# A change to a kernel

A Trainium2 kernel in raw Bass. Each change is traced through the code before it is run; then its result is given, and at the end why.

## The inputs

From the reference program:

~~~python
D_MODEL = 1024
BATCH = 1
SEQ = 512
DEPTH = 2
DEC_BATCH = 8
DEC_SEQ = 1
PAST_LEN = 4096
PAGE_SIZE = 128
CHUNK = 128
A_GROUPS = 4
D_A = D_MODEL // 2
A_GROUP_DIM = D_A // A_GROUPS
D_B = D_MODEL // 2
CONV_B_WIDTH = 3
D_C = D_MODEL // 2
CONV_C_WIDTH = 31
N_BRANCHES = 3
D_BR = D_MODEL // 2
D_IN = 2 * D_A + 3 * D_B + 2 * D_C + N_BRANCHES * D_MODEL
N_KEYS = 128
N_EXPERTS = N_KEYS * N_KEYS
PEER_HEADS = 8
PEER_TOPK = 16
D_KEY = 256
D_KEY_HALF = D_KEY // 2
PEER_BLOCK = 128
EPS = 1e-6
kernel_name = "gated_branch_chunkmlp_shortconv_conformer_peer_decode"
_drawn_inputs = setup_inputs
def setup_inputs(seed: int = 0) -> dict:
    key = jax.random.key(seed)
    ks = jax.random.split(key, 30)
    f32 = jnp.float32
    nrm = lambda k, shape, s: jax.random.normal(k, shape, f32) * s
    return {
        "x_prompt": nrm(ks[0], (BATCH, SEQ, D_MODEL), 1.0),
        "x_sample": nrm(ks[1], (DEC_BATCH, DEC_SEQ, D_MODEL), 1.0),
        "c_prompt": nrm(ks[2], (BATCH, D_MODEL), 1.0),
        "c_sample": nrm(ks[3], (DEC_BATCH, D_MODEL), 1.0),
        "state_conv_b": nrm(ks[4], (DEPTH, DEC_BATCH, CONV_B_WIDTH - 1, D_B), 0.5),
        "state_conv_c": nrm(ks[5], (DEPTH, DEC_BATCH, CONV_C_WIDTH - 1, D_C), 0.5),
        "norm_g": 1.0 + nrm(ks[6], (DEPTH, 2, D_MODEL), 0.1),
        "final_g": 1.0 + nrm(ks[7], (D_MODEL,), 0.1),
        "ada_w": nrm(ks[8], (DEPTH, D_MODEL, 6 * D_MODEL), 0.5 * D_MODEL ** -0.5),
        "ada_b": nrm(ks[9], (DEPTH, 6 * D_MODEL), 0.05),
        "w_in": nrm(ks[10], (DEPTH, D_MODEL, D_IN), D_MODEL ** -0.5),
        "ln_a_g": 1.0 + nrm(ks[11], (DEPTH, D_A), 0.1),
        "ln_a_b": nrm(ks[12], (DEPTH, D_A), 0.1),
        "w_spatial": nrm(ks[13], (DEPTH, A_GROUPS, CHUNK, CHUNK), CHUNK ** -0.5),
        "b_spatial": 1.0 + nrm(ks[14], (DEPTH, A_GROUPS, CHUNK), 0.1),
        "conv_b_w": nrm(ks[15], (DEPTH, CONV_B_WIDTH, D_B), CONV_B_WIDTH ** -0.5),
        "conv_c_w": nrm(ks[16], (DEPTH, CONV_C_WIDTH, D_C), CONV_C_WIDTH ** -0.5),
        "conv_c_b": nrm(ks[17], (DEPTH, D_C), 0.1),
        "ln_c_g": 1.0 + nrm(ks[18], (DEPTH, D_C), 0.1),
        "ln_c_b": nrm(ks[19], (DEPTH, D_C), 0.1),
        "w_branch": nrm(ks[20], (DEPTH, N_BRANCHES, D_BR, D_MODEL), D_BR ** -0.5),
        "w_out": nrm(ks[21], (DEPTH, D_MODEL, D_MODEL), D_MODEL ** -0.5),
        "peer_w_query": nrm(ks[22], (DEPTH, D_MODEL, PEER_HEADS * D_KEY), D_MODEL ** -0.5),
        "peer_sub_keys": nrm(ks[23], (DEPTH, PEER_HEADS, 2, N_KEYS, D_KEY_HALF), D_KEY_HALF ** -0.5),
        "peer_u": nrm(ks[24], (DEPTH, N_EXPERTS, D_MODEL), D_MODEL ** -0.5),
        "peer_v": nrm(ks[25], (DEPTH, N_EXPERTS, D_MODEL), PEER_HEADS ** -0.5),
    }
def setup_inputs(seed=0):
    import zlib
    import numpy as np
    out = dict(_drawn_inputs(seed))
    spreads = {}
    factors = {'b_spatial': 2.833, 'ln_c_g': 2.865, 'ln_c_b': 3.403}
    for name, (base, spread) in spreads.items():
        noise = np.random.default_rng([zlib.crc32(name.encode()), seed]).standard_normal(out[name].shape)
        drawn = base * np.exp(spread * noise) if base else spread * noise
        out[name] = __import__('jax').numpy.asarray(drawn.astype(out[name].dtype))
    for name, factor in factors.items():
        out[name] = (out[name] * factor).astype(out[name].dtype)
    return out
~~~

## The kernel

This version passes the check below. Parts that the changes do not touch are left out, as marked.

~~~python
from contextlib import ExitStack
import concourse.bass as bass
from concourse import mybir
F32 = mybir.dt.float32
F32R = mybir.dt.float32r
U32 = mybir.dt.uint32
ALU = mybir.AluOpType
ACT = mybir.ActivationFunctionType
AX_X = mybir.AxisListType.X
P = 128
D = 1024
KC = D // P
SEQ = 512
NS = 8
T = SEQ + NS
HT = T // 2
H1P = SEQ - HT
NC = 1 + NS
DEPTH = 2
BC = 4
WB, WC = 3, 31
# ... lines 22 to 27 left out
GT = T - ND
RT_TOK, RT_N = 98, 4
# ... lines 30 to 36 left out
ROWS = 5
NEG = -3.0e38
T_V, T_U, T_B, T_C, T_BB, T_BR, T_O, T_Q, T_EU, T_ED = 0, 4, 8, 16, 24, 28, 64, 72, 88, 216
# ... lines 40 to 44 left out
    i, s = divmod(p, MIX)
    return T_Q + 4 * i + s if s < 4 else T_EU + i
# ... lines 47 to 55 stand in the diff
    TILE_STEP |= {4 * BATCHES * _l + len(NEXT_STEPS) + n: (_l, w) for n, w in enumerate((GAP_1,) * 4 + OWN_STEPS[4:])}
assert len(OWN_STEPS) + len(NEXT_STEPS) == NMOD and sorted(TILE_STEP) == list(range(4 * FIRST_BATCHES, NMOD * DEPTH))
# ... lines 58 to 63 stand in the diff
def loads_at(l, w):
    return [g for g in RAW_TILES if TILE_STEP[g][0] == l and TILE_STEP.get(before(g)) == (l, w - 1)]
def loads_first(l):
    return [g for g in RAW_TILES if TILE_STEP[g][0] == l and (before(g) is None or TILE_STEP[before(g)][0] < l)]
def batches_at(l, w):
    return [g // 4 for g in tiles_at(l, w) if g % 4 == 3]
# ... lines 70 to 79 left out
def sq_sums_by(j, g):
    return sum(len(sq_groups(i)) for i in range(j)) + g + 1
def sq_adds_by(j, g):
    return sum(len(s) > 1 for i in range(j) for s in sq_groups(i)) + sum(len(s) > 1 for s in sq_groups(j)[0:g + 1])
# ... lines 84 to 108 left out
        self.eng, self.sem, self.n = eng, sem, 0
# ... lines 110 to 114 left out
    def link(self, ins):
        self.do(ins)
        self.settle()
# ... lines 118 to 123 left out
def build(nc, stream, x_t, c_t, final_g, ada_params, params, hist_b, hist_c, sub_keys,
# ... lines 125 to 131 left out
    with ExitStack() as ctx:
        def sb(stack, name, shape, dt=F32):
            return stack.enter_context(nc.sbuf_tensor(name, shape, dt))
        def sem(name):
            return ctx.enter_context(nc.semaphore(name))
        raw = sb(ctx, "raw", [P, 4, KC, P])
        w_hi = sb(ctx, "w_hi", [P, 4, KC, P], F32R)
        w_lo = sb(ctx, "w_lo", [P, 4, KC, P], F32R)
        a_hi = sb(ctx, "a_hi", [P, KC * T], F32R)
        a_lo = sb(ctx, "a_lo", [P, KC * T], F32R)
# ... lines 142 to 148 stand in the diff
        fin_g = sb(ctx, "fin_g", [P, KC])
        ident = sb(ctx, "ident", [P, P])
        ones = sb(ctx, "ones", [P, P])
        iota_f = sb(ctx, "iota_f", [P, P])
        eps_t = sb(ctx, "eps_t", [P, 1])
        root_of_one = sb(ctx, "root_of_one", [P, 1])
        own_row = sb(ctx, "own_row", [P, 1])
        base_v = sb(ctx, "base_v", [P, 1])
        tmp8 = sb(ctx, "tmp8", [P, NS])
        first = ExitStack()
        cond = sb(first, "cond", [P, KC, NC])
        iota_u = sb(first, "iota_u", [P, P], U32)
        own_row_u = sb(first, "own_row_u", [P, 1], U32)
        first.close()
        samples_c = ExitStack()
        prod_c = sb(samples_c, "prod_c", [P, NS, WC])
        samples_c.close()
# ... lines 166 to 174 stand in the diff
        mix_t = sb(taps, "mix_t", [P, SEQ])
        taps.close()
# ... lines 177 to 183 stand in the diff
        vs_t = sb(trunk, "vs_t", [P, BC, NS])
        ada_raw = sb(trunk, "ada_raw", [P, 2, KC, P])
        early = ExitStack()
        v_tok = sb(early, "v_tok", [P, 5, 512])
        cin = sb(early, "cin", [P, BC, WB - 1 + SEQ])
        cin_s = sb(early, "cin_s", [P, BC, NS, WB])
        prod_s = sb(early, "prod_s", [P, BC, NS, WB])
        fac = sb(early, "fac", [P, 2, T])
        early.close()
        ada_first = ExitStack()
        last_first = sb(ada_first, "last_first", [P, 4, KC, P])
        ada_first.close()
        late = ExitStack()
        sig = sb(late, "sig", [P, BC, T])
        y_hi = sb(late, "y_hi", [P, BC, T], F32R)
        y_lo = sb(late, "y_lo", [P, BC, T], F32R)
        late.close()
        trunk.close()
        peer = ExitStack()
        rows = sb(peer, "rows", [P, ROWS, D])
# ... lines 204 to 244 left out
        gs.close()
        down = ExitStack()
# ... lines 247 to 250 left out
        down.close()
        turned.close()
        third = ExitStack()
        hid_in2 = sb(third, "hid_in2", [P, 4, ND])
        gate_in2 = sb(third, "gate_in2", [P, GBN, 4 * GB])
        third.close()
        peer.close()
        pg = ctx.enter_context(nc.psum_tensor("pg", [P, 2, 2, 512], F32))
        pm = ctx.enter_context(nc.psum_tensor("pm", [P, 4, 512], F32))
# ... lines 260 to 262 left out
        ada_in = [sem("ada_in0"), sem("ada_in1")]
        gap_in = sem("gap_in")
        par_in = sem("par_in")
        keys_in = sem("keys_in")
# ... lines 267 to 272 stand in the diff
        hi_ready, lo_ready = sem("hi_ready"), sem("lo_ready")
        prod = sem("prod")
# ... lines 275 to 280 left out
        vt_prod, vt_ready, mix_prod, mix_free = (sem(n) for n in ("vt_prod", "vt_ready", "mix_prod", "mix_free"))
# ... lines 282 to 284 left out
        yhi_ready, y_ready = sem("yhi_ready"), sem("y_ready")
# ... lines 286 to 307 left out
        own_act, own_dve, own_pool = sem("own_act"), sem("own_dve"), sem("own_pool")
        def p_(name, rows=slice(0, P)):
            a, b = PAR[name]
            return par[rows, a:b]
        def act_chunk(t, k, h):
            return t[:, k * T + h * HT:k * T + (h + 1) * HT]
        def ring(hi, slot):
            return (w_hi if hi else w_lo)[:, slot]
        def gated_parts(g):
            if g % 2:
                return tuple(t[:, 0:4 * ND].rearrange("p (j t) -> p j t", j=4) for t in (a_hi, a_lo))
# ... lines 319 to 327 left out
        def samples(t):
            return t[:, :].rearrange("p (k t) -> p k t", k=KC)[:, :, SEQ:T]
# ... lines 330 to 332 left out
            hid_in01[:, z].rearrange("p j t -> p (j t)"), gate_in01[:, z].rearrange("p b x -> p (b x)"))]
        def square_of(j, n):
# ... lines 335 to 340 stand in the diff
            if b < FIRST_BATCHES:
                return pg[:, b // 2, b % 2]
            return pg[:, 1, 0] if in_gap(4 * b) else pm[:, 2 + b % 2]
        PARTS = ((0, 0, HT, 0, HT), (1, 0, H1P, HT, SEQ))
        block = ctx.enter_context(nc.Block())
        @block.sync
        def _(sp):
# ... lines 348 to 353 left out
            for b, n in enumerate(FIRST_ORDER):
# ... lines 355 to 361 left out
            for l in range(DEPTH):
                if l == 0:
                    sp.dma_start(fin_g[:, :], final_g).then_inc(fin_in, 16)
                    sp.wait_ge(ada_used, 4)
# ... lines 366 to 376 left out
                with sp.Fori(0, NBLK // 4) as i:
                    for s in range(4):
# ... lines 379 to 382 left out
                        sp.dma_start(hid_tok[:, bass.ds(i * 4 + s, 1), :].rearrange("p o t -> p (o t)"), hid[:, s, ND:T]).then_inc(hid_out[s], 16)
# ... lines 384 to 392 left out
        def _(pool):
            own = Steps(pool, own_pool)
            own.do(pool.memset(ident[:, :], 0.0))
# ... lines 396 to 401 left out
            own.do(pool.affine_select(out=ident[:, :], in_=ident[:, :], compare_op=ALU.not_equal, fill=1.0,
                                      base=0, pattern=[[-1, P]], channel_multiplier=1))
# ... lines 404 to 409 stand in the diff
                if l:
                    pool.wait_ge(x_upd, l * KC)
# ... lines 412 to 421 left out
                if l == 0:
                    pool.wait_ge(ada_used, 4 * FIRST_BATCHES)
# ... lines 424 to 439 left out
                pool.dma_start(hb_p[bass.ds(l, 1)].rearrange("o p c w -> p (o c) w"), cin[:, :, SEQ:SEQ + WB - 1]).then_inc(early_out, 16)
# ... lines 441 to 444 left out
                pool.dma_start(hc_p[bass.ds(l, 1)].rearrange("o p c w -> p (o c) w"), glu[:, :, SEQ:SEQ + WC - 1]).then_inc(late_out, 16)
# ... lines 446 to 448 left out
                pool.wait_ge(a_part, (l + 1) * (2 * KC))
# ... lines 450 to 484 left out
        def _(act):
            own = Steps(act, own_act)
            def split(l, q, k):
                s = k % 4
                act.wait_ge(raw_in[s], (l * RAW_PER_SLOT + q + (1 + k // 4)) * 16)
                act.copy(ring(True, s), raw[:, s]).then_inc(hi_ready, 1)
# ... lines 491 to 510 left out
                act.activation(root_of_one[:, 0:1], ones[:, 0:1], ACT.Sqrt)
            def ada_rows(b):
# ... lines 513 to 525 stand in the diff
            def ada_before(l, w):
                for g in loads_at(l, w):
                    act.wait_ge(ada_used, before(g) + 1)
# ... lines 529 to 532 left out
            def modulate(l, w):
                shift = 3 * KC * w
                nth = (l * 2 + w) * (KC + 1)
                def prompt(k, n):
                    act.wait_ge(nb_ready, nth + n)
                    act.activation(a_hi[:, k * T:k * T + SEQ], merged[:, k, 0:SEQ], ACT.Identity, bias=mod[:, shift + k, 0:1]
                                   ).then_inc(hi_of_nb, 1)
                def of_samples(n):
                    act.wait_ge(nb_ready, nth + n)
                    act.copy(samples(a_hi), merged[:, :, SEQ:T]).then_inc(hi_of_nb, 1)
                if l == 0 and w == 0:
                    act.wait_ge(mod_taken, FIRST_BATCHES)
# ... lines 545 to 547 left out
                    act.wait_ge(mod_taken, FIRST_BATCHES + 1)
# ... lines 549 to 555 left out
                for k in range(1, KC):
                    prompt(k, k + 2)
# ... lines 558 to 563 stand in the diff
                if l == 0:
                    act.wait_ge(x_in, 16)
# ... lines 566 to 584 left out
                modulate(l, 0)
                ada_after(l, GAP_1)
# ... lines 587 to 592 stand in the diff
                    if t < 4:
                        act.wait_ge(v_prod, l * 4 + (t + 1))
# ... lines 595 to 598 left out
                freed = loads_at(l, T_U)
                for k in range(4):
                    split(l, 1, k)
                    if freed and k % 2:
                        act.wait_ge(ada_used, before(freed[k // 2]) + 1)
# ... lines 604 to 606 left out
                act.sem_inc(v_std, 1)
                for c in range(BC):
# ... lines 609 to 614 stand in the diff
                for c in range(BC):
                    n = T_B + 2 * c
                    ada_before(l, n)
                    if c >= 2:
# ... lines 619 to 624 stand in the diff
                    act.wait_ge(prod, l * NM + (n + 2))
                    split(l, 1, 8 + 2 * c + 1)
                    ada_after(l, n + 1)
                for c in range(BC):
# ... lines 629 to 635 left out
                    if c == 0:
                        act.wait_ge(vt_prod, l + 1)
                        for g in range(BC):
                            own.do(act.copy(vs_t[:, g, :], pm[:, 0, g * P + P - NS:g * P + P]))
                        own.settle()
                        act.sem_inc(vt_ready, 1)
                    act.wait_ge(prod, l * NM + (n + 2))
                    split(l, 1, 16 + 2 * c + 1)
# ... lines 644 to 649 stand in the diff
                def merged_hi(ks):
                    for k in ks:
                        act.wait_ge(merged_ready, l * KC + (k + 1))
                        act.copy(a_hi[:, k * T:(k + 1) * T], merged[:, k, :]).then_inc(mhi_ready, 1)
                act.wait_ge(early_out, (l + 1) * (16 * (2 + BC)))
                act.wait_ge(src_ready, l * 3 + 2)
                for b in range(3):
                    for step in range(12):
                        n = T_BR + 12 * b + step
# ... lines 659 to 667 left out
                        else:
                            q = (step - 4) if step < 6 else step - 8
                            m = M_BR + 16 * b + (4 + 2 * q if q < 2 else 8 + 2 * q)
# ... lines 671 to 676 stand in the diff
                            act.wait_ge(src_ready, l * 3 + (b + 1))
                            own.link(act.copy(y_hi[:, :, :], ys[:, b, :, :]))
# ... lines 679 to 738 left out
                def split_m(m):
                    act.wait_ge(raw_in[m % 4], (l * RAW_PER_SLOT + (1 + m // 4)) * 16)
                    act.copy(ring(True, m % 4), raw[:, m % 4]).then_inc(hi_ready, 1)
# ... lines 742 to 831 left out
        def _(dve):
            own = Steps(dve, own_dve)
            tt = dve.tensor_tensor
            def split(l, m, s):
                dve.wait_ge(hi_ready, l * NT + m + 1)
                tt(ring(False, s), raw[:, s], ring(True, s).bitcast(F32), ALU.subtract).then_inc(lo_ready, 1)
# ... lines 838 to 849 left out
            def norm(l, w):
                at = 3 * KC * w
                nth = (l * 2 + w) * (KC + 1)
                def scaled(k):
                    dve.scalar_tensor_tensor(out=merged[:, k, 0:SEQ], in0=x[:, k, 0:SEQ], scalar=mod_scale[:, w, k, 0:1],
                                             in1=rstd[:, 0:SEQ], op0=ALU.mult, op1=ALU.mult).then_inc(nb_ready, 1)
                def low(k, n):
                    dve.wait_ge(hi_of_nb, nth + n)
                    dve.scalar_tensor_tensor(out=a_lo[:, k * T:k * T + SEQ], in0=merged[:, k, 0:SEQ], scalar=mod[:, at + k, 0:1],
                                             in1=a_hi[:, k * T:k * T + SEQ].bitcast(F32), op0=ALU.add, op1=ALU.subtract).then_inc(a_part, 1)
# ... lines 860 to 900 left out
            def add_square(l, base, n):
                dve.wait_ge(sq_ready, l * (2 * KC) + (base * KC + n + 1))
                group = next(g for g in sq_groups(l * 2 + base) if n in g)
                sum_ = square_of(l * 2 + base, group[0])
# ... lines 905 to 910 stand in the diff
                    n = FIRST_ORDER[b]
                dve.wait_ge(ada_prod, b + 1)
                own.link(tt(mod[:, 4 * n:4 * n + 4, :], ada_bank(b)[:, 0:4 * NC].rearrange("p (m c) -> p m c", c=NC),
                            spread(ada_par[:, layer, 4 * n:4 * n + 4], NC, 4), ALU.add))
                dve.sem_inc(mod_taken, 1)
# ... lines 916 to 918 left out
            def scale_of(l, w):
                at = KC + 3 * KC * w
# ... lines 921 to 926 stand in the diff
                    take_ada(0)
                    dve.wait_ge(x_in, 16)
# ... lines 929 to 931 left out
                else:
                    split(l, 2, 2)
                    split(l, 3, 3)
# ... lines 935 to 940 stand in the diff
                    own.link(dve.bn_stats(v_stat[:, t, :], v_tok[:, t, :]))
                    own.link(dve.bn_aggr(v_mv[:, t, :], v_stat[:, t, :]))
# ... lines 943 to 948 left out
                for c in range(BC):
                    ada_taken(l, T_U + c)
                    for t in ((0, 1), (2, 3), (4,), ())[c]:
                        own.do(dve.tensor_scalar(v_tok[:, t, :], v_tok[:, t, :], v_mv[:, t, 0:1], v_rstd[:, t:t + 1],
                                                 ALU.subtract, ALU.mult))
                    own.settle()
# ... lines 955 to 960 stand in the diff
                    dve.wait_ge(fac_ready, l * 8 + (count + 1))
# ... lines 962 to 964 left out
                    own.do(tt(wide[:, c, w - 1 + HT:w - 1 + SEQ], pg[:, g, 1, 0:H1P], fac[:, c % 2, HT:SEQ], ALU.mult))
                    own.do(tt(narrow[:, c, :, w - 1], pg[:, g, 1, H1P:HT], fac[:, c % 2, SEQ:T], ALU.mult))
                    release(g)
                    dve.sem_inc(fac_used, 1)
# ... lines 969 to 974 stand in the diff
                    ada_taken(l, n + 1)
# ... lines 976 to 978 left out
                def conv_b(c):
                    own.link(dve.tensor_scalar(ys[:, 0, c, 0:SEQ], cin[:, c, 0:SEQ], w_b[:, c, 0:1], None, ALU.mult))
                    for k in range(1, WB):
                        own.link(dve.scalar_tensor_tensor(out=ys[:, 0, c, 0:SEQ], in0=cin[:, c, k:k + SEQ], scalar=w_b[:, c, k:k + 1],
                                                          in1=ys[:, 0, c, 0:SEQ], op0=ALU.mult, op1=ALU.add))
                def conv_b_samples():
# ... lines 985 to 987 left out
                    for c in range(BC):
                        own.do(dve.tensor_reduce(ys[:, 0, c, SEQ:T], prod_s[:, c], AX_X, ALU.add))
                    own.settle()
                def mix(l, g, first):
                    dve.wait_ge(mix_prod, l * BC + (first + 1))
                    own.link(tt(mix_t[:, :].rearrange("p (c t) -> p c t", c=4), pm[:, g, :].rearrange("p (c t) -> p c t", c=4),
                                p_("b_s")[:, g * P:(g + 1) * P].unsqueeze(1).to_broadcast([P, 4, P]), ALU.add))
                    own.do(tt(ys[:, 1, g, 0:SEQ], mix_t[:, :], ys[:, 1, g, 0:SEQ], ALU.mult))
# ... lines 996 to 1015 left out
                taps = [(c, k) for c in range(BC) for k in range(WC)]
                def conv_c(n):
                    for c, k in [taps.pop(0) for _ in range(min(n, len(taps)))]:
                        if k == 0:
                            own.link(dve.tensor_scalar(ys[:, 2, c, 0:SEQ], glu[:, c, 0:SEQ], w_c[:, c, 0:1],
                                                       p_("conv_c_b")[:, c:c + 1], ALU.mult, ALU.add))
                        else:
                            own.link(dve.scalar_tensor_tensor(out=ys[:, 2, c, 0:SEQ], in0=glu[:, c, k:k + SEQ], scalar=w_c[:, c, k:k + 1],
                                                              in1=ys[:, 2, c, 0:SEQ], op0=ALU.mult, op1=ALU.add))
                def conv_c_samples(c):
                    own.link(tt(prod_c[:, :, :], glu_s[:, c], w_c[:, c, :].unsqueeze(1).to_broadcast([P, NS, WC]), ALU.mult))
                    own.link(dve.tensor_reduce(tmp8[:, :], prod_c[:, :, :], AX_X, ALU.add))
                    own.link(dve.tensor_scalar(ys[:, 2, c, SEQ:T], tmp8[:, :], p_("conv_c_b")[:, c:c + 1], None, ALU.add))
                for c in range(BC):
                    take(l, T_BB + c + 1)
                    ada_taken(l, T_BB + c)
                    for h in range(2):
# ... lines 1033 to 1038 stand in the diff
                own.restart()
                def centre_c():
# ... lines 1041 to 1044 left out
                    for c in range(BC):
                        own.do(tt(ys[:, 2, c, :], ys[:, 2, c, :], mean[:, :], ALU.subtract))
# ... lines 1047 to 1056 left out
                def merged_lo(ks):
                    for k in ks:
                        dve.wait_ge(mhi_ready, l * KC + (k + 1))
                        tt(a_lo[:, k * T:(k + 1) * T], merged[:, k, :], a_hi[:, k * T:(k + 1) * T].bitcast(F32), ALU.subtract
                           ).then_inc(mlo_ready, 1)
                dve.wait_ge(early_out, (l + 1) * (16 * (2 + BC)))
                for b in range(3):
                    for step in range(12):
                        n = T_BR + 12 * b + step
                        if not (step < 4 or 6 <= step < 10):
# ... lines 1067 to 1080 left out
                            for d in (2 * q, 2 * q + 1) if b else ():
                                own.link(tt(merged[:, d, :], merged[:, d, :], sig[:, d % 4, :], ALU.add))
# ... lines 1083 to 1088 stand in the diff
                            dve.wait_ge(yhi_ready, l * 3 + (b + 1))
                            own.link(tt(y_lo[:, :, :], ys[:, b, :, :], y_hi[:, :, :].bitcast(F32), ALU.subtract))
                            dve.sem_inc(y_ready, 1)
                        conv_c(BR_TAPS[b][step])
                        if (b, step) in SAMPLES_AT:
                            conv_c_samples(SAMPLES_AT.index((b, step)))
# ... lines 1095 to 1230 left out
                def take_gates(n):
                    dve.wait_ge(gate_hi_taken, l * NSUB + (n + 1))
                    to = gates_of(n)
# ... lines 1234 to 1241 left out
                def gated_lo(g):
                    hi, lo = gated_parts(g)
# ... lines 1244 to 1246 left out
                def add_row(k):
# ... lines 1248 to 1251 left out
                    else:
                        dve.wait_ge(row_used, l * PICKS + k + ROWS)
                        dve.scalar_tensor_tensor(out=acc_tok[:, :], in0=v, scalar=coef[:, k:k + 1], in1=acc_tok[:, :],
                                                 op0=ALU.mult, op1=ALU.add).then_inc(row_used, 1)
# ... lines 1256 to 1300 left out
                for n, d in enumerate(UPDATE_ORDER):
                    dve.wait_ge(down_done, l * KC + n + 1)
                    dve.scalar_tensor_tensor(out=x[:, d, 0:SEQ], in0=bank(d)[:, 0:SEQ], scalar=mod[:, 5 * KC + d, 0:1],
                                             in1=x[:, d, 0:SEQ], op0=ALU.mult, op1=ALU.add).then_inc(x_upd, 1)
# ... lines 1305 to 1319 left out
        def _(pe):
            def both(outs, w, a, first, last):
# ... lines 1322 to 1324 left out
                for h in range(2):
                    mm = pe.matmul(outs[h], w[1], a[h][0], start=False, stop=last)
# ... lines 1327 to 1333 left out
            def product(parity, s, rhs, ks=range(KC)):
                outs = [pg[:, parity, h, 0:HT] for h in range(2)]
                for n, k in enumerate(ks):
                    mm = both(outs, (w_hi[:, s, k, :], w_lo[:, s, k, :]), [rhs(n, h) for h in range(2)], n == 0, n == len(ks) - 1)
                mm.then_inc(prod, 1)
            def square_sum(l, base, g):
# ... lines 1340 to 1345 left out
                for h in range(2):
                    mm = pe.matmul(pm[:, h, 0:HT], ones[:, :], square[:, h * HT:(h + 1) * HT], start=g == 0, stop=g == len(groups) - 1)
                mm.then_inc(sq_used, 1)
            def first_ada(b):
                pe.wait_ge(first_in[b], 16)
                for k in range(KC):
                    if b >= 2 and k == KC // 2:
                        ada_turn(b - 1)
                    mm = pe.matmul(ada_bank(b)[0:NC, :], cond_silu[:, k, :], first_tiles[b][:, :, k, :], start=k == 0, stop=k == KC - 1)
                mm.then_inc(ada_used, 4)
            def ada_tile(g):
                b, s = divmod(g, 4)
                if in_gap(g):
                    pe.wait_ge(gap_in, g // NMOD * 64)
                    tile = gap_tiles[s]
                else:
                    z, turns = RAW_TILES.index(g) % 2, RAW_TILES.index(g) // 2
                    pe.wait_ge(ada_in[z], (turns + 1) * 16)
                    tile = ada_raw[:, z]
                if s == 0:
                    pe.wait_ge(mod_taken, b)
                for k in range(KC):
# ... lines 1368 to 1386 stand in the diff
                    for n in range(KC):
                        square_sum(l, 0, n)
# ... lines 1389 to 1399 left out
                def v_parts(t, k):
                    t0 = t * P if t < 4 else T - P
                    tok = slice(k * T + t0, k * T + t0 + P)
                    hi, lo = w_hi[:, :, k, :], w_lo[:, :, k, :]
                    out = pm[:, t % 4, :]
                    pe.matmul(out, a_hi[:, tok], hi, start=k == 0, stop=False)
                    pe.matmul(out, a_hi[:, tok], lo, start=False, stop=False)
                    return pe.matmul(out, a_lo[:, tok], hi, start=False, stop=k == KC - 1)
                weights(l, 3)
                pe.wait_ge(std_ready, l * 4 + 2)
                for k in range(KC):
                    pe.wait_ge(a_part, l * (2 * KC) + k + 1)
                    for t in range(4):
                        mm = v_parts(t, k)
                        if k == KC - 1:
                            mm.then_inc(v_prod, 1)
# ... lines 1416 to 1419 left out
                for k in range(KC):
                    mm = v_parts(4, k)
                mm.then_inc(prod, 4)
# ... lines 1423 to 1426 left out
                for w in range(T_U, T_C):
                    weights(l, w)
                    if w == T_U + 1:
                        pe.wait_ge(mod_taken, l * BATCHES + FIRST_BATCHES + (2 if l else 1))
# ... lines 1431 to 1435 left out
                pe.wait_ge(mod_taken, l * BATCHES + (FIRST_BATCHES + 3) + 1)
                for g in range(BC):
                    mm = pe.transpose(pm[:, 0, g * P:(g + 1) * P], v_tok[:, 4, g * P:(g + 1) * P], ident[:, :])
                mm.then_inc(vt_prod, 1)
                for g in (1, 2, 3):
                    for c in range(4):
                        mm = pe.matmul(pm[:, g, c * P:(c + 1) * P], v_tok[:, c, g * P:(g + 1) * P],
                                       p_("w_s")[:, g * P:(g + 1) * P], start=True, stop=True)
                    mm.then_inc(mix_prod, 1)
# ... lines 1445 to 1450 left out
                for c in range(4):
                    mm = pe.matmul(pm[:, 0, c * P:(c + 1) * P], v_tok[:, c, 0:P], p_("w_s")[:, 0:P], start=True, stop=True)
                mm.then_inc(mix_prod, 1)
# ... lines 1454 to 1460 left out
                for b in range(3):
                    for step in range(12):
# ... lines 1463 to 1469 left out
                        else:
                            q = (step - 4) if step < 6 else step - 8
                            if q == 0:
                                pe.wait_ge(y_ready, l * 3 + (b + 1))
# ... lines 1474 to 1482 left out
                        if b == 1 and step == 9:
                            pe.wait_ge(conv_ready, l + 1)
                            for c in range(BC):
                                for h in range(2):
                                    mm = pe.matmul(pm[:, h, 0:HT], ones[:, :], ys[:, 2, c, h * HT:(h + 1) * HT], start=c == 0, stop=c == BC - 1)
                            mm.then_inc(c_sum, 1)
                        if b == 1 and step == 10:
                            pe.wait_ge(mod_taken, (l + 1) * BATCHES + 1)
                            for c in range(BC):
                                pe.wait_ge(c_sq, l * BC + (c + 1))
                                for h in range(2):
                                    mm = pe.matmul(pm[:, 2 + h, 0:HT], ones[:, :], sq[:, c % 2, h * HT:(h + 1) * HT], start=c == 0, stop=c == BC - 1)
                                mm.then_inc(c_sqsum, 1)
                for ks in (range(4), range(4, 6), range(6, KC)):
                    for s in range(2):
# ... lines 1498 to 1500 left out
                        for k in ks:
                            pe.wait_ge(mlo_ready, l * KC + k + 1)
                            mm = both([pg[:, s, h, 0:HT] for h in range(2)], (w_hi[:, s, k, :], w_lo[:, s, k, :]),
                                      [chunk(k, h) for h in range(2)], k == 0, k == KC - 1)
                        if ks[-1] == KC - 1:
                            mm.then_inc(prod, 1)
# ... lines 1507 to 1519 left out
                def scores(l, i, s):
# ... lines 1521 to 1527 left out
                    pe.matmul(pm[:, b + 1, 0:P], q_t[:, s % 2, ND:T], k, start=True, stop=True).then_inc(s_prod, 1)
# ... lines 1529 to 1531 left out
                for k in range(KC):
                    pe.wait_ge(a_part, l * (2 * KC) + KC + k + 1)
                    for s in range(2):
                        mm = both([pg[:, s, h, 0:HT] for h in range(2)], (w_hi[:, s, k, :], w_lo[:, s, k, :]),
                                  [chunk(k, h) for h in range(2)], k == 0, k == KC - 1)
                        if k == KC - 1:
                            mm.then_inc(prod, 1)
                ada_step(l, GAP_2 + 1)
                scores(l, 0, 0)
                if l + 1 < DEPTH:
                    pe.wait_ge(mod_taken, (l + 1) * BATCHES + FIRST_BATCHES + 1)
# ... lines 1543 to 1553 left out
                def gates(l, i, n):
# ... lines 1555 to 1557 left out
                    for t in range(GS):
                        mm = pe.matmul(pm[:, t // 2, t % 2 * 2 * P:(t % 2 + 1) * 2 * P].rearrange("p (z j) -> p z j", z=2),
                                       one_i[:, n % 2, t, :], one_j[:, n % 2, :, t, :], start=True, stop=True)
                    mm.then_inc(g_prod, 1)
                for k in range(FIRST_UP, FIRST_UP + PIECES):
                    up(l, 0, k)
                for i in range(RT_N):
# ... lines 1565 to 1568 left out
                    for c in range(3):
                        mm = pe.transpose(pm[:, 0, c * RT_TOK:(c + 1) * RT_TOK], picked[0:RT_TOK, c, :], ident[0:RT_TOK, 0:RT_TOK])
                    mm.then_inc(rt_prod, 1)
# ... lines 1572 to 1585 left out
                def turn_samples(l):
                    pe.wait_ge(x_upd, l * KC + 1)
                    for d in range(KC):
                        mm = pe.transpose(pm[:, 0, d * 32:(d + 1) * 32], acc_tok[P - 32:P, d * P:(d + 1) * P], ident[P - 32:P, P - 32:P])
                    mm.then_inc(smp_prod, 1)
                def down_block(l, i, j, b, first=False, last=False):
# ... lines 1592 to 1594 left out
                    hi, lo = gated_parts(b)
                    if last:
                        pe.wait_ge(row_used, (l + 1) * PICKS + ROWS)
                    for d in UPDATE_ORDER:
# ... lines 1599 to 1603 left out
                        mm = pe.matmul(out, w_lo[:, j, d, :], hi[:, j, :], start=False, stop=last)
# ... lines 1605 to 1608 left out
                    mm.then_inc(prod, 1)
# ... lines 1610 to 1684 left out
def kernel(**inputs):
# ... lines 1686 to 1695 left out
    def rows(a):
# ... lines 1697 to 1701 left out
~~~

## The check

Each version is built for the chip and then run in the instruction-level simulator with its race detector on. The run must end, and the outputs must be finite and agree with the reference within bounds. A version can fail by a data race, a semaphore race, a deadlock, NaN or inf, wrong values, a read of memory that it has not written, or a refusal by the build. The simulator fills memory that was never written with NaN and refuses most reads of bytes that still belong to an earlier tile. The race detector takes semaphore waits and drains, with what follows from them, as order. Queue order serves between TensorE's matmuls and transposes, except in the row-tile case below; on another engine it does not order a compute instruction's write after an earlier compute instruction's read, whatever the distance. It also counts as data races, when nothing orders them, two engines on one PSUM bank and 32-partition quadrant, reads included; two matmuls from different row tiles of one tiling mode into one bank and quadrant; and two Pool instructions in which different Q7 cores both read or both write the same 16 partitions, the cores being counted from each operand's start partition. A wait on an engine's compute instruction covers its earlier compute instructions. Most reads of SBUF or PSUM bytes last written under another tensor's name are refused, padding included.

## Change 1, to the kernel above

~~~diff
--- before.py
+++ after.py
@@ -47,9 +47,10 @@
 BATCHES = NMOD // 4
 FIRST_BATCHES = 2 * KC // 4
 FIRST_ORDER = (2, 3, 0, 1)
-OWN_STEPS = (3, 3, 4, 5, *range(6, 14), *range(T_BB, T_BR), *range(T_BR, T_BR + 16))
+PAIR_EARLY, PAIR_LATE = (3, 5, 7, 9, 11, 13, T_BB + 1, T_BB + 3), tuple(range(T_BR + 25, T_O, 2))
+OWN_STEPS = (*(w for w in PAIR_EARLY for _ in range(2)), *range(T_BR, T_BR + 16))
 GAP_1, GAP_2 = T_V + 1, T_O + KC
-NEXT_STEPS = (*range(T_BR + 24, T_O + 2), GAP_2, GAP_2)
+NEXT_STEPS = (*(w for w in PAIR_LATE for _ in range(2)), T_O, T_O + 1, GAP_2, GAP_2)
 TILE_STEP = {4 * FIRST_BATCHES + n: (0, w) for n, w in enumerate(OWN_STEPS)}
 for _l in range(1, DEPTH):
     TILE_STEP |= {4 * BATCHES * _l + n: (_l - 1, w) for n, w in enumerate(NEXT_STEPS)}
@@ -58,6 +59,12 @@
 RAW_TILES = [g for g in sorted(TILE_STEP) if TILE_STEP[g][1] != GAP_1]
 def tiles_at(l, w):
     return [g for g in TILE_STEP if TILE_STEP[g] == (l, w)]
+def paired(g):
+    return TILE_STEP.get(g, (0, 0))[1] in PAIR_EARLY + PAIR_LATE
+def pair_at(l, w):
+    return next((g for g in tiles_at(l, w) if paired(g)), None)
+def pairs_before(g):
+    return sum(paired(i) for i in TILE_STEP if i < g) // 2
 def before(g):
     n = RAW_TILES.index(g)
     return RAW_TILES[n - 2] if n >= 2 else None
@@ -142,7 +149,9 @@
         x = sb(ctx, "x", [P, KC, T])
         par = sb(ctx, "par", [P, NPAR])
         ada_par = sb(ctx, "ada_par", [P, DEPTH, NMOD + 2 * KC])
-        ada_row = sb(ctx, "ada_row", [NC, 512])
+        ada_row = sb(ctx, "ada_row", [2 * NC, 512])
+        both_parts = sb(ctx, "both_parts", [2 * NC, NC])
+        c_parts = sb(ctx, "c_parts", [P, KC, 2 * NC], F32R)
         cond_silu = sb(ctx, "cond_silu", [P, KC, NC])
         mod = sb(ctx, "mod", [P, NMOD, NC])
         mod_scale = sb(ctx, "mod_scale", [P, 2, KC, NC])
@@ -166,9 +175,17 @@
         trunk = ExitStack()
         sq = sb(trunk, "sq", [P, 2, T])
         rstd = sb(trunk, "rstd", [P, T])
+        early_pair = ExitStack()
+        early_hi = sb(early_pair, "early_hi", [P, 2, KC, P], F32R)
+        early_lo = sb(early_pair, "early_lo", [P, 2, KC, P], F32R)
+        early_pair.close()
         merged = sb(trunk, "merged", [P, KC, T])
         glu = sb(trunk, "glu", [P, BC, WC - 1 + SEQ])
         glu_s = sb(trunk, "glu_s", [P, BC, NS, WC])
+        late_pair = ExitStack()
+        late_hi = sb(late_pair, "late_hi", [P, 2, KC, P], F32R)
+        late_lo = sb(late_pair, "late_lo", [P, 2, KC, P], F32R)
+        late_pair.close()
         ys = sb(trunk, "ys", [P, 3, BC, T])
         taps = ExitStack()
         past_mean = sb(taps, "past_mean", [P, SEQ])
@@ -177,7 +194,7 @@
         centred = ExitStack()
         mean = sb(centred, "mean", [P, T])
         centred.close()
-        taps_end = sb(trunk, "taps_end", [P, 2 * SEQ])
+        taps_end = sb(trunk, "taps_end", [P, SEQ])
         v_stat = sb(trunk, "v_stat", [P, 5, 6])
         v_mv = sb(trunk, "v_mv", [P, 5, 2])
         v_rstd = sb(trunk, "v_rstd", [P, 5])
@@ -267,6 +284,7 @@
         consts = sem("consts")
         passed = sem("passed")
         silu_ready = sem("silu_ready")
+        c_parts_ready, pair_hi_ready, pair_lo_ready = sem("c_parts_ready"), sem("pair_hi_ready"), sem("pair_lo_ready")
         ada_used, ada_row_ready, ada_prod, mod_taken = (sem(n) for n in ("ada_used", "ada_row_ready", "ada_prod", "mod_taken"))
         sq_ready, sq_added, sq_used = sem("sq_ready"), sem("sq_added"), sem("sq_used")
         std_ready, nb_ready, hi_of_nb, a_part = (sem(n) for n in ("std_ready", "nb_ready", "hi_of_nb", "a_part"))
@@ -335,6 +353,8 @@
             if j == 0:
                 return sq[:, n % 2, :]
             return sq[:, n, :] if n < 2 else merged[:, n - 2, :]
+        def pair_parts(w):
+            return (early_hi, early_lo) if w in PAIR_EARLY else (late_hi, late_lo)
         def in_gap(g):
             return TILE_STEP.get(g, (0, 0))[1] == GAP_1
         def ada_bank(b):
@@ -404,6 +424,7 @@
             own.do(pool.tensor_copy(iota_f[:, :], iota_u[:, :]))
             own.do(pool.tensor_copy(own_row[:, :], own_row_u[:, :]))
             own.settle()
+            own.link(pool.tensor_tensor(both_parts[:, :], ident[0:2 * NC, 0:NC], ident[0:2 * NC, NC:2 * NC], ALU.add))
             pool.sem_inc(consts, 1)
             own.restart()
             for l in range(DEPTH):
@@ -513,13 +534,27 @@
                 act.wait_ge(ada_used, 4 * (b + 1))
                 if 0 < b < FIRST_BATCHES:
                     act.wait_ge(ada_prod, b)
-                own.link(act.copy(ada_row[:, :], ada_bank(b)[0:NC, :]))
+                rows = 2 * NC if paired(4 * b) else NC
+                own.link(act.copy(ada_row[0:rows, :], ada_bank(b)[0:rows, :]))
                 act.sem_inc(ada_row_ready, 1)
             def load_ada(g):
                 layer, n = divmod(g, NMOD)
                 act.sem_inc(passed, 1)
                 z = RAW_TILES.index(g) % 2
                 act.dma_start(ada_raw[:, z], stream[layer * (NMOD + NT) + n]).then_inc(ada_in[z], 16)
+            def pair_hi(l, w):
+                g = pair_at(l, w)
+                if g is None:
+                    return
+                act.wait_ge(ada_used, g)
+                if w == PAIR_EARLY[0] or (l and w == PAIR_EARLY[2]):
+                    act.wait_ge(a_part, l * (2 * KC) + KC)
+                if w == PAIR_LATE[0]:
+                    act.wait_ge(y_ready, l * 3 + 2)
+                for z in range(2):
+                    n = RAW_TILES.index(g + z)
+                    act.wait_ge(ada_in[n % 2], (n // 2 + 1) * 16)
+                    act.copy(pair_parts(w)[0][:, z], ada_raw[:, n % 2]).then_inc(pair_hi_ready, 1)
             def load_gap(l, n):
                 act.sem_inc(passed, 1)
                 act.dma_start(gap_tiles[n], stream[l * (NMOD + NT) + 4 * FIRST_BATCHES + n]).then_inc(gap_in, 16)
@@ -558,6 +593,7 @@
             act.wait_ge(cond_in, 16)
             act.wait_ge(consts, 1)
             own.link(act.activation(cond_silu[:, :, :], cond[:, :, :], ACT.Silu))
+            own.link(act.copy(c_parts[:, :, 0:NC], cond_silu[:, :, :]))
             act.sem_inc(silu_ready, 1)
             own.restart()
             for l in range(DEPTH):
@@ -587,6 +623,8 @@
                 if l:
                     for g in loads_first(l):
                         load_ada(g)
+                if l == 0:
+                    pair_hi(l, T_V + 3)
                 own.restart()
                 act.wait_ge(trunk_init, l + 1)
                 for t in range(5):
@@ -609,6 +647,7 @@
                     if c:
                         ada_before(l, T_U + c)
                     read_product(l, T_U + c + 1, c, lambda h, c=c: ys[:, 1, c, h * HT:(h + 1) * HT], ACT.Gelu_apprx_tanh)
+                    pair_hi(l, T_U + c + 1)
                     split(l, 2, c)
                     ada_after(l, T_U + c)
                 act.sem_inc(u_ready, 1)
@@ -619,6 +658,7 @@
                         act.wait_ge(fac_used, l * 8 + (c - 1))
                     read_product(l, n + 1, 0, lambda h, c=c: fac[:, c % 2, h * HT:(h + 1) * HT], ACT.Copy)
                     act.sem_inc(fac_ready, 1)
+                    pair_hi(l, n + 1)
                     split(l, 1, 8 + 2 * c)
                     ada_after(l, n)
                     ada_before(l, n + 1)
@@ -644,6 +684,7 @@
                 for c in range(BC):
                     ada_before(l, T_BB + c)
                     act.wait_ge(prod, l * NM + (T_BB + c + 1))
+                    pair_hi(l, T_BB + c + 1)
                     split(l, 7, c)
                     ada_after(l, T_BB + c)
                 own.restart()
@@ -671,6 +712,7 @@
                             if b == 2 and q >= 2:
                                 merged_hi(range(4) if q == 2 else range(4, 6))
                             act.wait_ge(prod, l * NM + (m + 2))
+                        pair_hi(l, n + 1)
                         split(l, 0, n + 4)
                         ada_after(l, n)
                         if step == 2:
@@ -905,6 +947,14 @@
                 own.link(tt(sum_, sum_, square_of(l * 2 + base, n), ALU.add))
                 if n == group[-1]:
                     dve.sem_inc(sq_added, 1)
+            def pair_lo(l, w):
+                g = pair_at(l, w)
+                if g is None:
+                    return
+                hi, lo = pair_parts(w)
+                for z in range(2):
+                    dve.wait_ge(pair_hi_ready, 2 * pairs_before(g) + z + 1)
+                    tt(lo[:, z], ada_raw[:, RAW_TILES.index(g + z) % 2], hi[:, z].bitcast(F32), ALU.subtract).then_inc(pair_lo_ready, 1)
             def take_ada(b):
                 layer, n = divmod(b, BATCHES)
                 if b < FIRST_BATCHES:
@@ -921,6 +971,9 @@
                 own.link(dve.tensor_scalar(mod_scale[:, w], mod[:, at:at + KC, :], 1.0, None, ALU.add))
                 own.link(tt(mod_scale[:, w], mod_scale[:, w], spread(ada_par[:, l, NMOD + w * KC:NMOD + (w + 1) * KC], NC, KC), ALU.mult))
             dve.wait_ge(consts, 1)
+            dve.wait_ge(silu_ready, 1)
+            own.link(tt(c_parts[:, :, NC:2 * NC], cond_silu[:, :, :], c_parts[:, :, 0:NC].bitcast(F32), ALU.subtract))
+            dve.sem_inc(c_parts_ready, 1)
             dve.wait_ge(ada_par_in, 16)
             for l in range(DEPTH):
                 if l == 0:
@@ -935,6 +988,8 @@
                     root(l * 2)
                 norm(l, 0)
                 ada_taken(l, GAP_1 + 2)
+                if l == 0:
+                    pair_lo(l, T_V + 3)
                 own.restart()
                 for t in range(5):
                     dve.wait_ge(v_gelu, l * 5 + (t + 1))
@@ -955,6 +1010,7 @@
                     if c >= 2:
                         wide = p_(("ln_a_g", "ln_a_b")[c - 2]).unsqueeze(1).to_broadcast([P, 5, 512])
                         own.link(tt(v_tok[:, :, :], v_tok[:, :, :], wide, (ALU.mult, ALU.add)[c - 2]))
+                    pair_lo(l, T_U + c + 1)
                     split(l, T_B + c, c)
                 dve.sem_inc(v_ready, 1)
                 def times_factor(l, n, c, wide, narrow, w, count):
@@ -969,6 +1025,7 @@
                 dve.wait_ge(trunk_init, l + 1)
                 for c in range(BC):
                     n = T_B + 2 * c
+                    pair_lo(l, n + 1)
                     split(l, n + 4, 0 if c % 2 == 0 else 2)
                     times_factor(l, n + 1, c, cin, cin_s, WB, c)
                     ada_taken(l, n)
@@ -1033,6 +1090,7 @@
                         s_ = slice(h * HT, (h + 1) * HT)
                         own.do(tt(ys[:, 0, c, s_], pg[:, c % 2, h, 0:HT], ys[:, 0, c, s_], ALU.mult))
                     release(c)
+                    pair_lo(l, T_BB + c + 1)
                     split(l, T_BB + 4 + c, c)
                     conv_c(BB_TAPS[c])
                 dve.sem_inc(src_ready, 2)
@@ -1083,6 +1141,7 @@
                                 dve.sem_inc(sig_used, 1)
                                 if b == 2:
                                     dve.sem_inc(merged_ready, 1)
+                        pair_lo(l, n + 1)
                         split(l, n + 4, step % 4)
                         ada_taken(l, n)
                         if step == 2:
@@ -1368,19 +1427,37 @@
                     mm = pe.matmul(ada_bank(b)[0:NC, s * P:(s + 1) * P], cond_silu[:, k, :], tile[:, k, :],
                                    start=k == 0, stop=k == KC - 1)
                 mm.then_inc(ada_used, 1)
+            def ada_pair(g):
+                b, h = g // 4, g % 4 // 2
+                if h == 0:
+                    pe.wait_ge(mod_taken, b)
+                pe.wait_ge(pair_lo_ready, 2 * pairs_before(g) + 2)
+                out = ada_bank(b)[0:2 * NC, 2 * h * P:2 * (h + 1) * P].rearrange("p (s m) -> p s m", s=2)
+                for k in range(KC):
+                    for z, part in enumerate(pair_parts(TILE_STEP[g][1])):
+                        mm = pe.matmul(out, c_parts[:, k, :], part[:, :, k, :], start=k + z == 0, stop=k + z == KC)
+                mm.then_inc(ada_used, 2)
             def ada_turn(b):
                 pe.wait_ge(ada_row_ready, b + 1)
                 pe.sem_inc(passed, 1)
                 for s in range(4):
-                    mm = pe.transpose(ada_bank(b)[:, s * NC:(s + 1) * NC], ada_row[:, s * P:(s + 1) * P], ident[0:NC, 0:NC])
+                    to = ada_bank(b)[:, s * NC:(s + 1) * NC]
+                    if paired(4 * b):
+                        mm = pe.matmul(to, ada_row[:, s * P:(s + 1) * P], both_parts[:, :], start=True, stop=True)
+                    else:
+                        mm = pe.transpose(to, ada_row[0:NC, s * P:(s + 1) * P], ident[0:NC, 0:NC])
                 mm.then_inc(ada_prod, 1)
             def ada_step(l, w):
                 for b in batches_at(l, w - 1):
                     ada_turn(b)
                 for g in tiles_at(l, w):
-                    ada_tile(g)
+                    if not paired(g):
+                        ada_tile(g)
+                    elif g % 2 == 0:
+                        ada_pair(g)
             pe.wait_ge(consts, 1)
             pe.wait_ge(silu_ready, 1)
+            pe.wait_ge(c_parts_ready, 1)
             for l in range(DEPTH):
                 if l == 0:
                     first_ada(0)
~~~

### Trace

1. Hunks in order.
- Step tables: `PAIR_EARLY` = (3,5,7,9,11,13,25,27), `PAIR_LATE` = (53,55,57,59,61,63); new `OWN_STEPS` and `NEXT_STEPS`.
- Helpers `paired`, `pair_at`, `pairs_before`.
- `ada_row` goes to 18 rows; `both_parts` [18,9] and `c_parts` [P,8,18] F32R are new.
- `early_hi/lo` are laid under `merged`, `late_hi/lo` under `ys`.
- `taps_end` goes from 2*SEQ to SEQ columns.
- Three semaphores; `pair_parts`; Pool builds `both_parts`.
- ACT: wider `ada_row` copy, `pair_hi`, `c_parts` high half, calls in the V, U, B, BB and BR phases.
- DVE: `pair_lo`, `c_parts` low half, matching calls.
- PE: `ada_pair`, `ada_turn` with `both_parts`, `ada_step` dispatch, wait on `c_parts_ready`.

2. Counts. `OWN_STEPS` has 8*2+16 = 32 entries and `NEXT_STEPS` 6*2+4 = 16, so the sum is NMOD = 48. Layer 0 pairs are tiles 16..31 at steps 3..27, and 32..47 are single at 28..43. Tiles 48..59 are late pairs and 60..63 single. Tiles 64..67 are in GAP_1, 68..79 paired, 80..95 single. No batch of four mixes kinds, so `paired(4 * b)` is sound.

3. Accumulation flags. Does `start=k + z == 0, stop=k + z == KC` fire once each? The start fires at k=0, z=0 only; k+z=8 only at k=7, z=1. The output is 18 partitions by 256 fp32 columns, inside one bank. The second half's start clears the bank's bits, as the Trainium skill's PSUM page says, but the first half is then finished and its data stays. Closed.

4. Arithmetic. Rows 0..8 hold c_hi*(w_hi+w_lo), rows 9..17 c_lo*(w_hi+w_lo). `ident[0:18,0:9] + ident[0:18,9:18]` stacks two identities, so `ada_row.T @ both_parts` adds the halves into [128,9]. `own.link` precedes `pool.sem_inc(consts, 1)`, so PE sees `both_parts` written. `c_parts` low follows `silu_ready` and is covered by `c_parts_ready`. The values are right.

5. First pair, a possible deadlock? ACT `pair_hi(0, 3)` waits `ada_used` >= 16 (four batches of 4), `a_part` >= 8 and `ada_in`. DVE gives `a_part` in `norm(l, 0)`, ahead of `pair_lo`. PE waits `pair_lo_ready` >= 2 and adds 2, making 18. ACT's waits for 17 and 18 in the U loop then pass. For tile 68 in layer 1, `pairs_before` = 14, so PE waits for 30. No cycle is visible.

6. `early_*` against `merged`: 16384 bytes against 8*520*4 = 16640. The last `low` waits all nine `hi_of_nb`, so `a_part` >= 8 covers both engines' reads of `merged`; the wait is repeated in layer 1 at step 7, its first early pair. `act.wait_ge(ada_used, g)` frees the copy between pairs. The last use is step 27, and `merged` is written again only after later products, so PE has read by then.

7. `late_*` against `ys`: 16384 bytes lie in branches 0 and 1 (16640 bytes). `act.wait_ge(y_ready, l * 3 + 2)` follows DVE's `y_lo` of branch 1, which itself waits for `y_hi`. Branch 2, read by `c_sum`, starts beyond. Closed.

8. `taps_end`. What reserves the bytes of `mix_t`? In scope `taps`, `past_mean` takes 512*4 = 2048 bytes at a base B and `mix_t` the next 2048: [B+2048, B+4096). The scope closes. `mean` reuses B and closes. Then `taps_end = sb(trunk, "taps_end", [P, SEQ])` takes only [B, B+2048). Before, with 2*SEQ, it took [B, B+4096) and covered `mix_t` exactly.

9. What now lies under `mix_t`? From B+2048: `v_stat` 120 bytes, `v_mv` 40, `v_rstd` 20, `vs_t` 128, then `ada_raw` (2*4096 bytes). With 32-byte rounding the first four take 128+64+32+128 = 352. So `mix_t` covers all of `vs_t` and about 1696 bytes of `ada_raw[:, 0]`. Exact rounding does not matter: the overlap is far larger.

10. Is `ada_raw[:, 0]` idle during the mixing? The RAW_TILES index of tile 28 is 12, so z=0. `before(28)` is 26, at step 13, so tile 28 belongs to `loads_at(0, 14)`. ACT handles step 14 at c=3 of the B loop with `ada_before(l, n)` and `ada_after(l, n)`; the last line of `ada_before` is not printed, but the load must come between that freeing and the read at step 25. `load_ada` is `act.dma_start(ada_raw[:, z], ...).then_inc(ada_in[z], 16)`. The reader is `pair_hi(l, T_BB + c + 1)` with c=0.

11. When is `mix_t` written? PE makes the mix products after the B loop (`mix_prod`), and DVE `mix` waits only `dve.wait_ge(mix_prod, ...)` before `own.link(tt(mix_t[:, :]...`. Its call site is not printed, but its product is needed for `ys[:, 1]`, before branch 1. DVE has no printed wait on `ada_in[0]`; ACT takes tile 28's count only in `pair_hi` for step 25. So the DMA write of tile 28 and the DVE write of `mix_t` touch the same bytes unordered. Could `passed` or `ada_used` order them? Both concern issue or the earlier tile, and the Trainium skill's DMA page says only the full completion count means the data has landed.

12. `vs_t` suffers too. ACT writes it at c == 0 of the next loop after `vt_prod`, while the products for g = 1, 2, 3 follow the transposes on PE without a printed wait for `vt_ready`. Unless a left-out line waits for `vt_ready`, DVE's first `mix_t` write can meet ACT's `vs_t` write. `mean`, 2080 bytes, runs 32 bytes into `v_stat`, which is dead at that time; harmless.

13. If the DMA had landed first, `pair_hi` would read bytes last written under `mix_t`, a refusal of the stale-owner kind; but the unordered write in `mix` comes before that read. Tile values would be wrong after either. The pair scheme itself closes; the shrunken reservation is the fault. The forecast is a data race between `mix_t` and `ada_raw` or `vs_t`, with the foreign-bytes read as the second possibility.

Verdict before the run: it fails with a data race (chance of passing: 7 in 100).

### Result

The version failed with a data race.

~~~text
RaceCondition: Single-core race (core 0)
WRITE(mix_t) without proper synchronization with prior op WRITE(ada_raw) that updates ada_in0 to 112, but this WRITE only waited on ada_in0 >= 96. The prior op is SDMA packets on HWDGE queue of Activation (qActDynamicHW) engines 0,1,2,3,4,5,6,7,8,9,10,11,12,13,14,15 (#12 on engine 0).
Prior Instruction I-3480 : ACT DMACopy out=[dt.float32@ada_raw_set:[[2048, 128], [1, 1024]]] in=[dt.float32@stream_set+3670016:[[1024, 128], [1, 1024]]] queue=qActDynamicHW mode=Copy oob_is_err=True cce_op=AluOpType.bypass single_packet=False ant_dge_precooked=True  update:S[ada_in0]+=16
Current Instruction I-11069 : DVE TensorTensor wait:S[mix_prod]>=1 out=[dt.float32@mix_t_set:[[512, 128], [1, 512]]] in=[dt.float32@pm_set+512:[[2048, 128], [1, 512]], dt.float32@par_set+1664:[[2200, 128], [0, 4], [1, 128]]] op=AluOpType.add  update:S[own_dve]++1
~~~

## Trying a fix

Steps 8 to 11 found this fault. On `ada_in0`, 112 is the prior write's count: the seventh load, RAW index 12, tile 28. The `mix_t` write waited only for 96, the sixth. `mix_t` needs bytes reserved below `v_stat`; restoring 4096 bytes risks overflowing SBUF, so `past_mean` goes instead.

~~~diff
--- before.py
+++ after.py
@@ -189,5 +189,4 @@
         ys = sb(trunk, "ys", [P, 3, BC, T])
         taps = ExitStack()
-        past_mean = sb(taps, "past_mean", [P, SEQ])
         mix_t = sb(taps, "mix_t", [P, SEQ])
         taps.close()
@@ -195,5 +194,5 @@
         mean = sb(centred, "mean", [P, T])
         centred.close()
-        taps_end = sb(trunk, "taps_end", [P, SEQ])
+        taps_end = sb(trunk, "taps_end", [P, T])
         v_stat = sb(trunk, "v_stat", [P, 5, 6])
         v_mv = sb(trunk, "v_mv", [P, 5, 2])
~~~

`mix_t` (2048 bytes) and `mean` (2080) now share one base, and `taps_end` covers both. `mean` is likely written only after `c_sum`, behind `conv_ready` and the linked mixes. The late peak counts to 211456 bytes; restoring `2 * SEQ` would give 213472, above 208 KiB. Risks are an earlier unseen write of `mean`, and `ada_raw` meeting peer tensors from its lower place. Chance of passing: 76 in 100.

The patched version passed the check.

The pass confirms that `mix_t` and `mean` can share a base; the patched version was not run on a chip. The patch cures the fault by layout and adds no wait; it lays `mean` over all of `mix_t`, where the two shared only 32 bytes before. The order through `c_sum` rests on left-out lines. No run tested the 213472-byte total or the 32 extra bytes for `mean` alone.

## Why change 1 failed

The deciding rule is that two writes to the same bytes need an order between them, whatever the tensors are called. The check's race detector applies it. Before the change `taps_end` reserved all the bytes of `mix_t`, so no later tensor of `trunk` lay there and no wait was needed.

A chip could be harmed: if the DMA lands first and the `mix` calls, which are not printed, come before `pair_hi` reads the slot, part of tile 28 is overwritten before that read. Not run.

The trace in hindsight. The forecast of the trace was right, and steps 8 to 11 decided it.

Step 13 is false in "Tile values would be wrong after either": a load that lands after the last `mix_t` write leaves tile 28 intact, though it can spoil a live `mix_t`.

Step 10 rested on the unprinted last line of `ada_before`, step 11 on unprinted `mix` calls; the message settles both for this pair. The `vs_t` overlap of step 12 follows from the layout, but it is no race: the left-out lines wait for `vt_ready` before DVE's first `mix`. The patched version has neither that overlap nor the 32 bytes of `mean` in `v_stat`.

To carry over. When a placeholder that reserves the bytes of closed scopes is shrunk, add up every scope laid over it and compare the largest end with the new size. Then check which buffers move under any remainder, in-flight DMA targets first.
